# A change to a kernel

A Trainium2 kernel in Tile. Each change is traced through the code before it is run; then its result is given, and at the end why.

## The inputs

From the reference program:

~~~python
D_MODEL = 1024
BATCH = 1
SEQ = 1024
DEPTH = 2
CHUNK = 64
SB_HEADS = 8
SB_HEAD_DIM = D_MODEL // 16
SB_WIDTH = SB_HEADS * SB_HEAD_DIM
SB_BLOCK = 128
HG_HEAD_DIM = D_MODEL // 8
HG_HEADS = 4
HG_WIDTH = HG_HEADS * HG_HEAD_DIM
HG_CHUNK = CHUNK // 4
MIX_WIDTH = SB_WIDTH + HG_WIDTH
IN_WIDTH = 3 * SB_WIDTH + 4 * HG_WIDTH
SPLIT_POINTS = (SB_WIDTH, 2 * SB_WIDTH, 3 * SB_WIDTH,
                3 * SB_WIDTH + HG_WIDTH, 3 * SB_WIDTH + 2 * HG_WIDTH,
                3 * SB_WIDTH + 3 * HG_WIDTH)
CONV_WIDTH = 31
D_FF = 4 * D_MODEL
N_AB = (DEPTH + 1) // 2
N_CONV = DEPTH // 2
RMS_EPS = 1e-6
LN_EPS = 1e-5
kernel_name = "hybrid_stickbreak_hgrn2_conformer_trunk"
_first_inputs = setup_inputs
_narrow_inputs = setup_inputs
~~~

The reference program's inputs, by name, type and shape:

~~~text
x: float32 [1, 1024, 1024]
norm_mix_g: float32 [2, 1024]
norm_ffn_g: float32 [2, 1024]
w_in_ab: float32 [1, 1024, 3584]
w_out_ab: float32 [1, 1024, 1024]
hg_lb_logits: float32 [3, 512]
hg_norm_g: float32 [1, 4, 128]
conv_w_glu: float32 [1, 1024, 2048]
conv_b_glu: float32 [1, 2048]
conv_w_dw: float32 [1, 31, 1024]
conv_b_dw: float32 [1, 1024]
conv_ln_g: float32 [1, 1024]
conv_ln_b: float32 [1, 1024]
conv_w_pw: float32 [1, 1024, 1024]
conv_b_pw: float32 [1, 1024]
w_ff1: float32 [2, 1024, 4096]
w_ff2: float32 [2, 4096, 1024]
final_norm_g: float32 [1024]
~~~

## The kernel

This version passes the check below. Lines that stand in the diff are not repeated here, as marked.

~~~python
from contextlib import ExitStack
import concourse.bass as bass
import concourse.tile as tile
from concourse import mybir
from concourse.masks import make_identity
from concourse._compat import with_exitstack
F32 = mybir.dt.float32
F32R = mybir.dt.float32r
BF16 = mybir.dt.bfloat16
AF = mybir.ActivationFunctionType
ALU = mybir.AluOpType
PSUM = bass.MemoryType.PSUM
P = 128
D = 1024
T = 1024
H = 512
KT = D // P
# ... lines 18 to 23 stand in the diff
V_BGLU, V_DW, V_BDW, V_LNG, V_LNB, V_BPW, V_FIN = 48, 64, 312, 320, 328, 336, 344
NV = 352
@with_exitstack
def kernel_body(
    ctx: ExitStack,
    tc: tile.TileContext,
    xT: bass.AP,
    vecs: bass.AP,
    w_in: bass.AP,
    w_out: bass.AP,
    w_glu: bass.AP,
    w_pw: bass.AP,
    w_ff1: bass.AP,
    w_ff2: bass.AP,
    out: bass.AP,
):
    nc = tc.nc
    PE, ACT, DVE, POOL = nc.tensor, nc.scalar, nc.vector, nc.gpsimd
# ... lines 42 to 48 stand in the diff
    nc.scalar.dma_start(vec, vecs)
    ident = const.tile([P, P], F32, name="ident")
    make_identity(nc, ident)
    ones = const.tile([P, P], F32, name="ones")
    DVE.memset(ones, 1.0)
    nhalf = const.tile([P, 4], F32, name="nhalf")
    POOL.memset(nhalf, -0.5)
    o_dram = [tc.dram_tile([P, T], F32, name=f"o_dram{i}") for i in range(KT)]
    def panel(src, n):
        raw = wp.tile([P, KT * P], F32, tag="wraw", name="wraw", bufs=2)
        nc.sync.dma_start(raw[:, :n], src)
        hl = wp.tile([P, 2, KT * P], F32R, tag="whl", name="whl")
        with tc.high_priority(offset=PRIO):
            ACT.activation(hl[:, 0, :n], raw[:, :n], AF.Copy)
            DVE.tensor_tensor(hl[:, 1, :n], raw[:, :n], hl[:, 0, :n].bitcast(F32), ALU.subtract)
        return hl
    def gemm(ps, hl, mov, koff=0, start=True, stop=True):
        n = len(mov)
        for k in range(n):
            c = slice((k + koff) * P, (k + koff + 1) * P)
            hi, lo = mov[k]
            PE.matmul(ps, hl[:, 0, c], hi, start=start and k == 0, stop=False)
            PE.matmul(ps, hl[:, 0, c], lo, start=False, stop=False)
            PE.matmul(ps, hl[:, 1, c], hi, start=False, stop=stop and k == n - 1)
    def stats(pool, tag, src, count, eps, dst):
        ps = pool.tile([P, H], F32, tag=tag, name="st")
        for c in range(4):
            PE.matmul(ps[:, 2 * c:2 * c + 2], src[:, c * P:(c + 1) * P], ones[:, 0:2],
                      start=True, stop=True, skip_group_check=True)
        m = tp.tile([P, 4], F32, tag="st_m", name="st_m")
        DVE.tensor_scalar(m, ps[:, 0:8:2], 1.0 / count, eps, ALU.mult, ALU.add)
        r = tp.tile([P, 4], F32, tag="st_r", name="st_r")
        POOL.tensor_tensor(r, m, nhalf, ALU.pow)
        t = tp.tile([P, 4], F32, tag="st_t", name="st_t")
        DVE.tensor_tensor(t, r, r, ALU.mult)
        DVE.tensor_tensor(t, t, m, ALU.mult)
        DVE.tensor_scalar(t, t, -0.5, 1.5, ALU.mult, ALU.add)
        DVE.tensor_tensor(r, r, t, ALU.mult)
        pb = pool.tile([P, H], F32, tag=tag, name="stb")
        for c in range(4):
            dg = tp.tile([P, P], F32, tag="st_dg", name="st_dg")
            DVE.tensor_scalar(dg, ident, r[:, c:c + 1], None, ALU.mult)
            PE.matmul(pb[:, c * P:(c + 1) * P], ones, dg, start=True, stop=True, skip_group_check=True)
        ACT.activation(dst, pb, AF.Copy)
    def colsum_sq(src, each=None):
        acc = tp.tile([P, H], F32, tag="acc", name="acc", bufs=1)
        for k in range(KT):
            x = src(k)
            if each is not None:
                each(k, x)
            if k == 0:
                ACT.activation(acc, x, AF.Square)
            else:
                sq = tp.tile([P, H], F32, tag="sq", name="sq")
# ... lines 103 to 111 stand in the diff
    def utile(name):
# ... lines 113 to 134 stand in the diff
    mx = wk.tile([P, 4], F32, name="lbmx")
    ex = wk.tile([P, 3, 4], F32, name="lbex")
    DVE.tensor_tensor(mx, lg[:, 0], lg[:, 1], ALU.max)
    DVE.tensor_tensor(mx, mx, lg[:, 2], ALU.max)
    for r in range(3):
        DVE.tensor_tensor(ex[:, r], lg[:, r], mx, ALU.subtract)
    ACT.activation(ex, ex, AF.Exp)
    DVE.tensor_tensor(mx, ex[:, 0], ex[:, 1], ALU.add)
    DVE.tensor_tensor(mx, mx, ex[:, 2], ALU.add)
    DVE.reciprocal(mx, mx)
    DVE.tensor_tensor(lb, ex[:, 0], mx, ALU.mult)
    DVE.tensor_scalar(lbc, lb, -1.0, 1.0, ALU.mult, ALU.add)
    identb = wk.tile([P, P], BF16, name="identb")
    DVE.tensor_copy(identb, ident)
    negm = wk.tile([P, P], BF16, name="negm")
    POOL.memset(negm, 0.0)
    POOL.affine_select(negm, negm, pattern=[[-1, P]], compare_op=ALU.is_gt, fill=-1e30,
                       base=0, channel_multiplier=1)
    cmask = wk.tile([P, P], F32, name="cmask")
    POOL.memset(cmask, 1.0)
    POOL.affine_select(cmask, cmask, pattern=[[1, P]], compare_op=ALU.is_ge, fill=0.0,
                       base=0, channel_multiplier=-1)
# ... lines 157 to 387 stand in the diff
            ps = pm.tile([P, H], F32, tag="mm", name="mm")
            gemm(ps, hl, u)
            d = hs(hf)(n)
            with tc.high_priority(offset=PRIO):
                if bias is None:
# ... lines 393 to 413 stand in the diff
    cv = ctx.enter_context(tc.tile_pool(name="cv", bufs=1))
    pm2 = ctx.enter_context(tc.tile_pool(name="pm2", bufs=1, space=PSUM))
    def mm():
        return pm2.tile([P, H], F32, tag="mm2", name="mm2", bufs=4)
    def rt():
        return tq.tile([P, H], F32, tag="rbc", name="rbc", bufs=2)
# ... lines 420 to 432 stand in the diff
        for f0 in range(0, FT, GF):
            hid = []
            for f in range(f0, f0 + GF):
                hl = panel(w_ff1[layer, f], D)
                ps = mm()
                gemm(ps, hl, u)
                with tc.high_priority(offset=PRIO):
                    t = tq.tile([P, H], F32, tag="relu", name="relu")
                    ACT.activation(t, ps, AF.Relu)
                    hh = hid_p.tile([P, 2, H], F32R, tag="hid", name="hid")
                    ACT.activation(hh[:, 0], t, AF.Square)
                    s = tq.tile([P, H], F32, tag="sqr", name="sqr")
                    ACT.activation(s, t, AF.Square)
                    DVE.tensor_tensor(hh[:, 1], s, hh[:, 0].bitcast(F32), ALU.subtract)
                hid.append(hh)
                yield
            for n in range(KT):
                hl = panel(w_ff2[layer, n, :, f0 * P:(f0 + GF) * P], GF * P)
                ps = mm()
                gemm(ps, hl, parts(hid))
                d = hs(hf)(n)
                with tc.high_priority(offset=PRIO):
                    DVE.tensor_tensor(d, d, ps, ALU.add)
                yield
    halo = cv.tile([P, KT, HALO], F32, name="halo")
    def glu(hf, u, c):
        hl = panel(w_glu[KT + c], D)
        pg = pm.tile([P, H], F32, tag="mm", name="pg")
        gemm(pg, hl, u)
        hl = panel(w_glu[c], D)
        pa = pm.tile([P, H], F32, tag="mm", name="pa")
        gemm(pa, hl, u)
        a = cv.tile([P, HALO + H], F32, tag="ay", name="a", bufs=9)
        tg = tq.tile([P, H], F32, tag="tg", name="tg", bufs=1)
        with tc.high_priority(offset=PRIO):
            ACT.activation(tg, pg, AF.Sigmoid, bias=vec[:, V_BGLU + KT + c:V_BGLU + KT + c + 1])
            DVE.scalar_tensor_tensor(a[:, HALO:], pa, vec[:, V_BGLU + c:V_BGLU + c + 1], tg, ALU.add, ALU.mult)
            if hf == 0:
                POOL.memset(a[:, :HALO], 0.0)
                POOL.tensor_copy(halo[:, c], a[:, H:H + HALO])
            else:
                POOL.tensor_copy(a[:, :HALO], halo[:, c])
        return a
    def conv(a, c):
        y = cv.tile([P, HALO + H], F32, tag="ay", name="y", bufs=9)
        y = y[:, :H]
        w = lambda j: vec[:, V_DW + c * NTAP + j:V_DW + c * NTAP + j + 1]
        DVE.tensor_scalar(y, a[:, 0:H], w(0), vec[:, V_BDW + c:V_BDW + c + 1], ALU.mult, ALU.add)
        for j in range(1, NTAP):
            DVE.scalar_tensor_tensor(y, a[:, j:j + H], w(j), y, ALU.mult, ALU.add)
        return y
    def ln_silu(ys):
        acc = tp.tile([P, H], F32, tag="acc", name="lacc", bufs=1)
        DVE.tensor_tensor(acc, ys[0], ys[1], ALU.add)
        for c in range(2, KT):
            DVE.tensor_tensor(acc, acc, ys[c], ALU.add)
        ps = pm2.tile([P, H], F32, tag="st", name="mean")
        PE.matmul(ps, ones, acc, start=True, stop=True)
        mu = tp.tile([P, H], F32, tag="sq", name="mu")
        ACT.activation(mu, ps, AF.Copy, scale=1.0 / D)
        for c in range(KT):
            DVE.tensor_tensor(ys[c], ys[c], mu, ALU.subtract)
        r = rt()
        stats(pm2, "st", colsum_sq(lambda c: ys[c]), D, 1e-5, r)
        res = []
        for c in range(KT):
            DVE.tensor_tensor(ys[c], ys[c], r, ALU.mult)
            DVE.tensor_scalar(ys[c], ys[c], vec[:, V_LNG + c:V_LNG + c + 1],
                              vec[:, V_LNB + c:V_LNB + c + 1], ALU.mult, ALU.add)
            sg = tp.tile([P, H], F32, tag="sq", name="sg")
            ACT.activation(sg, ys[c], AF.Sigmoid)
            DVE.tensor_tensor(sg, ys[c], sg, ALU.mult)
            res.append(utile("cu"))
            split(res[c], sg)
        return parts(res)
    def pw(cu, hf):
        project(w_pw, cu, hf, V_BPW)
    def final(hf):
        r = rt()
        src = hs(hf)
        stats(pm2, "st", colsum_sq(src), D, 1e-6, r)
        for k in range(KT):
            o = tq.tile([P, H], F32, tag="sqr", name="fo")
            DVE.scalar_tensor_tensor(o, src(k), vec[:, V_FIN + k:V_FIN + k + 1], r, ALU.mult, ALU.mult)
            nc.scalar.dma_start(out[:, k, hf * H:(hf + 1) * H], o)
    def steps(gen, n=None):
        for _ in range(n if n is not None else 1000):
            if next(gen, gen) is gen:
                break
    def glu_conv(hf, u, gen, skip):
        ys = []
        for c in range(KT):
            a = glu(hf, u, c)
            ys.append(conv(a, c))
            if c >= skip:
                steps(gen, 4)
# ... lines 529 to 535 stand in the diff
    steps(m)
    ug = norm(0, V_MIX + 8)
    m = mlp(0, 1, ub)
    steps(m, 8)
    ys = glu_conv(0, ug, m, 0)
    cu = ln_silu(ys)
    steps(m)
    ug = norm(1, V_MIX + 8)
    pw(cu, 0)
    ua = mlp_norm(1, 0)
    m = mlp(1, 0, ua)
    ys = glu_conv(1, ug, m, 3)
    cu = ln_silu(ys)
    steps(m, 24)
    pw(cu, 1)
    ub = mlp_norm(1, 1)
    steps(m)
    final(0)
    m = mlp(1, 1, ub)
    steps(m)
    final(1)
def _panels(w):
    import numpy as np
    k, n = w.shape
    return np.ascontiguousarray(w.reshape(k // P, P, n // P, P).transpose(2, 1, 0, 3).reshape(n // P, P, k))
def _cols(v):
    import numpy as np
    return np.ascontiguousarray(v.reshape(-1, P).T)
# ... lines 564 to 569 stand in the diff
        _cols(a["conv_b_glu"]), dw, _cols(a["conv_b_dw"]), _cols(a["conv_ln_g"]), _cols(a["conv_ln_b"]),
        _cols(a["conv_b_pw"]), _cols(a["final_norm_g"])], axis=1)
# ... lines 572 to 578 stand in the diff
        "w_ff1": np.stack([_panels(w) for w in a["w_ff1"]]),
        "w_ff2": np.stack([_panels(w) for w in a["w_ff2"]]),
    }
def kernel(**inputs):
    import numpy as np
    import concourse.bacc as _bacc
    import concourse.tile as _tile
    from concourse import mybir as _mybir
    from concourse.bass_utils import run_bass_kernel_spmd as _run
    nc = _bacc.Bacc("TRN2", target_bir_lowering=False, num_devices=1)
    arrays = layout(inputs)
    args = [nc.dram_tensor(k, v.shape, _mybir.dt.from_np(v.dtype), kind="ExternalInput").ap()
            for k, v in arrays.items()]
    args.append(nc.dram_tensor("outT", (P, KT, T), F32, kind="ExternalOutput").ap())
    with _tile.TileContext(nc) as tc:
        kernel_body(tc, *args)
    r = _run(nc, [arrays], core_ids=[0])
    got = r.results[0]["outT"]
    return np.ascontiguousarray(got.transpose(2, 1, 0).reshape(1, T, D))
~~~

## The check

Each version is built for the chip and then run in the instruction-level simulator with its race detector on. The run must end, and the outputs must be finite and agree with the reference within bounds. A version can fail by a data race, a semaphore race, a deadlock, NaN or inf, wrong values, a read of memory that it has not written, or a refusal by the build. The simulator fills memory that was never written with NaN and refuses most reads of bytes that still belong to an earlier tile. Tile gives a tile its slot at its first write; tiles of one tag take their slots in the order in which the code first writes them, while other ready work may be reordered; a deadlock over slots is found when the kernel is built.

## Change 1, to the kernel above

~~~diff
--- before.py
+++ after.py
@@ -18,6 +18,7 @@
 FT = 32
 NTAP = 31
 HALO = NTAP - 1
+WT = 1
 GF = 8
 PRIO = 400
 V_MIX, V_FFN, V_LB, V_HGN = 0, 16, 32, 44
@@ -42,7 +43,7 @@
     const = ctx.enter_context(tc.tile_pool(name="const", bufs=1))
     wp = ctx.enter_context(tc.tile_pool(name="wp", bufs=3))
     up = ctx.enter_context(tc.tile_pool(name="up", bufs=16))
-    hx = ctx.enter_context(tc.tile_pool(name="hx", bufs=8))
+    hx = ctx.enter_context(tc.tile_pool(name="hx", bufs=2 * KT))
     tp = ctx.enter_context(tc.tile_pool(name="tp", bufs=2))
     pm = ctx.enter_context(tc.tile_pool(name="pm", bufs=2, space=PSUM))
     vec = const.tile([P, NV], F32, name="vec")
@@ -103,9 +104,6 @@
                 ACT.activation(sq, x, AF.Square)
                 DVE.tensor_tensor(acc, acc, sq, ALU.add)
         return acc
-    def split_scaled(t, x, g):
-        ACT.activation(t[:, 0], x, AF.Copy, scale=g)
-        DVE.scalar_tensor_tensor(t[:, 1], x, g, t[:, 0].bitcast(F32), ALU.mult, ALU.subtract)
     def split(t, x):
         ACT.activation(t[:, 0], x, AF.Copy)
         DVE.tensor_tensor(t[:, 1], x, t[:, 0].bitcast(F32), ALU.subtract)
@@ -113,22 +111,27 @@
         return up.tile([P, 2, H], F32R, tag="u", name=name)
     def parts(ts):
         return [(t[:, 0], t[:, 1]) for t in ts]
-    def htile(name, dtype=F32):
-        return hx.tile([P, T], dtype, tag="hx", name=name)
+    def htile(name):
+        return hx.tile([P, H], F32, tag="hx", name=name)
+    def scaled(src, gcol, r):
+        us = []
+        for k in range(KT):
+            t = tp.tile([P, H], F32, tag="sq", name="un")
+            DVE.scalar_tensor_tensor(t, src(k), vec[:, gcol + k:gcol + k + 1], r, ALU.mult, ALU.mult)
+            us.append(utile("u"))
+            split(us[k], t)
+        return parts(us)
     s1 = ctx.enter_context(ExitStack())
     wk = s1.enter_context(tc.tile_pool(name="wk", bufs=1))
     pz = s1.enter_context(tc.tile_pool(name="pz", bufs=2, space=PSUM))
-    rmix = htile("rmix")
     u0 = []
     for hf in range(2):
-        us = [utile("u") for _ in range(KT)]
-        def load(k):
-            x = wk.tile([P, T], F32, tag="ke" if k % 5 > 2 else "be", name="xk", bufs=2 if k % 5 > 2 else 3)[:, :H]
-            (nc.scalar if k % 2 else nc.sync).dma_start(x, xT[:, k, hf * H:(hf + 1) * H])
-            return x
-        acc = colsum_sq(load, lambda k, x: split_scaled(us[k], x, vec[:, V_MIX + k:V_MIX + k + 1]))
-        stats(pz, "tr", acc, D, 1e-6, rmix[:, hf * H:(hf + 1) * H])
-        u0.append(parts(us))
+        xs = [htile("xk") for _ in range(KT)]
+        for k in range(KT):
+            (nc.scalar if k % 2 else nc.sync).dma_start(xs[k], xT[:, k, hf * H:(hf + 1) * H])
+        rm = wk.tile([P, H], F32, tag="ot", name="rm", bufs=2)
+        stats(pz, "tr", colsum_sq(lambda k: xs[k]), D, 1e-6, rm)
+        u0.append(scaled(lambda k: xs[k], V_MIX, rm))
     lg = vec[:, V_LB:V_LB + 12].rearrange("p (r h) -> p r h", r=3)
     lb = const.tile([P, 4], F32, name="lb")
     lbc = const.tile([P, 4], F32, name="lbc")
@@ -157,231 +160,220 @@
     cm = cmask.rearrange("p (b s) -> p b s", s=32)
     POOL.affine_select(cm, cm, pattern=[[-32, 4], [0, 32]], compare_op=ALU.is_ge,
                        fill=0.0, base=0, channel_multiplier=1)
-    def panels(ns, order):
-        hls = {}
-        for i, hf in order:
-            if i not in hls:
-                hls[i] = panel(w_in[ns[i]], D)
+    N_QK, N_V, N_F, N_Q, N_I, N_G = 0, 8, 12, 16, 20, 24
+    kl = wk.tile([P, T], F32R, name="kl")
+    vh = {}
+    def v_proj(pr):
+        hl = panel(w_in[N_V + pr], D)
+        for h in range(2):
+            vh[2 * pr + h] = wk.tile([P, KT, P], F32R, tag="vh", name="vh", bufs=3)
+        for hf in range(2):
             ps = pm.tile([P, H], F32, tag="mm", name="mm")
-            gemm(ps, hls[i], u0[hf])
-            yield ns[i], hf, ps, rmix[:, hf * H:(hf + 1) * H]
-    def order(n):
-        return [(i, hf) for i in range(n) for hf in range(2)]
-    def evac(dst, ps, r):
+            gemm(ps, hl, u0[hf])
+            raw = wk.tile([P, H], F32, tag="raw", name="raw", bufs=2)
+            with tc.high_priority(offset=PRIO):
+                ACT.activation(raw, ps, AF.Copy)
+            pt = pz.tile([P, 4, P], F32, tag="tr", name="vtr")
+            for c in range(4):
+                PE.transpose(pt[:, c], raw[:, c * P:(c + 1) * P], ident)
+            for h in range(2):
+                dst = vh[2 * pr + h][:, 4 * hf:4 * hf + 4]
+                hi, lo = dst[:, :, 64 * h:64 * h + 64], dst[:, :, 64 - 64 * h:128 - 64 * h]
+                src = pt[:, :, 64 * h:64 * h + 64]
+                ACT.activation(hi, src, AF.Copy)
+                DVE.tensor_tensor(lo, src, hi.bitcast(F32), ALU.subtract)
+    def qk_proj(hd):
+        qs = wk.tile([P, T], F32R, tag="qs", name="qs", bufs=2)
+        kd = wk.tile([P, T], F32R, tag="kd", name="kd", bufs=2)
+        a, b = (slice(0, 64), slice(64, 128)) if hd % 2 == 0 else (slice(64, 128), slice(0, 64))
+        hl = panel(w_in[N_QK + hd], D)
+        for hf in range(2):
+            tk = slice(hf * H, (hf + 1) * H)
+            ps = pm.tile([P, H], F32, tag="mm", name="mm")
+            gemm(ps, hl, u0[hf])
+            with tc.high_priority(offset=PRIO):
+                ACT.activation(kd[b, tk], ps[b], AF.Copy)
+                ACT.activation(qs[a, tk], ps[a], AF.Copy)
+                DVE.tensor_tensor(kl[a, tk], ps[b], kd[b, tk].bitcast(F32), ALU.subtract)
+                DVE.tensor_tensor(qs[b, tk], ps[a], qs[a, tk].bitcast(F32), ALU.subtract)
+            nc.gpsimd.dma_start(kd[a, tk], kd[b, tk])
+        return qs, kd
+    def attn(hd, hf, qs, kd):
+        rows = slice(0, 64) if hd % 2 == 0 else slice(64, 128)
+        other = slice(64, 128) if hd % 2 == 0 else slice(0, 64)
+        ot = wk.tile([P, H], F32, tag="ot", name="ot", bufs=2)
+        av = pz.tile([P, H], F32, tag="av", name="av")
+        for g in range(2):
+            ws = []
+            for i in (4 * hf + 2 * g, 4 * hf + 2 * g + 1):
+                nk = (i + 1) * P
+                be = wk.tile([P, T], F32, tag="be", name="be", bufs=3)
+                ke = wk.tile([P, T], F32, tag="ke", name="ke", bufs=2)
+                q = slice(i * P, (i + 1) * P)
+                for c0 in range(0, nk, H):
+                    w = min(H, nk - c0)
+                    z = pz.tile([P, H], F32, tag="z", name="z")
+                    PE.matmul(z[:, :w], qs[:, q], kd[:, c0:c0 + w], start=True, stop=False)
+                    if c0 + w == nk:
+                        PE.matmul(z[:, w - P:w], identb, negm, start=False, stop=False,
+                                  skip_group_check=True)
+                    PE.matmul(z[:, :w], qs[rows, q], kl[rows, c0:c0 + w], start=False, stop=True)
+                    ACT.activation(ke[:, c0:c0 + w], z[:, :w], AF.Sigmoid, scale=-0.125)
+                    ACT.activation(be[:, c0:c0 + w], z[:, :w], AF.Sigmoid, scale=0.125)
+                kr = ke[:, 0:nk][:, ::-1]
+                DVE.tensor_tensor_scan(kr, kr, kr, 1.0, ALU.mult, ALU.min)
+                DVE.tensor_tensor(be[:, 0:nk - 1], be[:, 0:nk - 1], ke[:, 1:nk], ALU.mult)
+                ws.append(be)
+            nb = 4 * hf + 2 * g + 2
+            qo = g * 256
+            for b0 in range(nb - 2, -1, -2):
+                pt = pz.tile([P, 2, 256], F32, tag="tr", name="wtr")
+                last = b0 == nb - 2
+                for b in range(2):
+                    for i in range(2):
+                        if last and b == 1 and i == 0:
+                            continue
+                        PE.transpose(pt[:, b, i * P:(i + 1) * P],
+                                     ws[i][:, (b0 + b) * P:(b0 + b + 1) * P], ident)
+                wt = wk.tile([P, 2, 2, 256], F32R, tag="wt", name="wt", bufs=WT)
+                for bs, cs in ([(slice(0, 2), slice(0, 256))] if not last else
+                               [(slice(0, 1), slice(0, 256)), (slice(1, 2), slice(P, 256))]):
+                    ACT.activation(wt[:, 0, bs, cs], pt[:, bs, cs], AF.Copy)
+                    DVE.tensor_tensor(wt[:, 1, bs, cs], pt[:, bs, cs],
+                                      wt[:, 0, bs, cs].bitcast(F32), ALU.subtract)
+                def mul(b, part, start, stop):
+                    o = P if last and b == 1 else 0
+                    PE.matmul(av[:, qo + o:qo + 256], vh[hd][:, b0 + b, :], wt[:, part, b, o:],
+                              start=start, stop=stop, skip_group_check=not (start or stop))
+                mul(0, 0, last, False)
+                mul(1, 0, False, False)
+                mul(1, 1, False, False)
+                mul(0, 1, False, b0 == 0)
+        ACT.activation(ot[rows], av[other], AF.Copy)
+        DVE.tensor_tensor(ot[rows], av[rows], ot[rows], ALU.add)
+        nc.scalar.dma_start(o_dram[hd // 2][rows, hf * H:(hf + 1) * H], ot[rows])
+    two = lambda t: t.rearrange("p (b two) -> p b two", two=2)
+    bc = lambda t, n, s: t.unsqueeze(2).broadcast_to([P, n, s])
+    states = {}
+    def hg_proj(hd, hf, what, hl, t):
+        ps = pm.tile([P, H], F32, tag="mm", name="mm")
+        gemm(ps, hl, u0[hf])
         with tc.high_priority(offset=PRIO):
-            DVE.tensor_tensor(dst, ps, r, ALU.mult)
-    def attn_proj(pr):
-        first = [(0, 0), (1, 0), (2, 0), (0, 1), (1, 1), (2, 1)]
-        qs = wk.tile([P, 2, T], F32R, tag="qs", name="qs")
-        kd = wk.tile([P, 2, T], F32R, tag="kd", name="kd")
-        kl = htile("kl", F32R)
-        vh = wk.tile([P, KT, 2, P], F32R, tag="vh", name="vh")
-        for n, hf, ps, r in panels([pr, 4 + pr, 8 + pr], order(3) if pr else first):
-            tk = slice(hf * H, (hf + 1) * H)
-            raw = wk.tile([P, H], F32, tag="raw", name="raw", bufs=2)
-            evac(raw, ps, r)
-            a, b = slice(0, 64), slice(64, 128)
-            if n < 8:
-                t = qs if n < 4 else kd
-                ACT.activation(t[a, 0, tk], raw[a], AF.Copy)
-                ACT.activation(t[b, 1, tk], raw[b], AF.Copy)
-            if n < 4:
-                DVE.tensor_tensor(qs[b, 0, tk], raw[a], qs[a, 0, tk].bitcast(F32), ALU.subtract)
-                DVE.tensor_tensor(qs[a, 1, tk], raw[b], qs[b, 1, tk].bitcast(F32), ALU.subtract)
-            elif n < 8:
-                nc.gpsimd.dma_start(kd[b, 0, tk], kd[a, 0, tk])
-                nc.gpsimd.dma_start(kd[a, 1, tk], kd[b, 1, tk])
-                DVE.tensor_tensor(kl[a, tk], raw[a], kd[a, 0, tk].bitcast(F32), ALU.subtract)
-                DVE.tensor_tensor(kl[b, tk], raw[b], kd[b, 1, tk].bitcast(F32), ALU.subtract)
+            if what == "f":
+                t["f"] = ff = htile("hf")
+                t["k"] = kk = htile("hk")
+                ACT.activation(ff, ps, AF.Sigmoid)
+                DVE.tensor_scalar(ff, ff, lbc[:, hd:hd + 1], lb[:, hd:hd + 1], ALU.mult, ALU.add)
+                DVE.tensor_scalar(kk, ff, -1.0, 1.0, ALU.mult, ALU.add)
+            elif what == "q":
+                t["q"] = htile("hq")
+                ACT.activation(t["q"], ps, AF.Copy)
+            elif what == "i":
+                raw = wk.tile([P, H], F32, tag="raw", name="raw", bufs=2)
+                ACT.activation(raw, ps, AF.Copy)
             else:
-                pt = pz.tile([P, 4, 2, 64], F32, tag="tr", name="vtr")
-                ptf = pt.rearrange("p c h d -> p c (h d)")
-                for c in range(4):
-                    PE.transpose(ptf[:, c], raw[:, c * P:(c + 1) * P], ident)
-                dst = vh[:, 4 * hf:4 * hf + 4]
-                ACT.activation(dst[:, :, :, 0:64], pt, AF.Copy)
-                DVE.tensor_tensor(dst[:, :, :, 64:128], pt, dst[:, :, :, 0:64].bitcast(F32), ALU.subtract)
-        return qs, kd, kl, vh
-    def attn(pr, hf, qs, kd, kl, vh):
-        if True:
-            ot = wk.tile([P, H], F32, tag="ot", name="ot", bufs=2)
-            for h in range(2):
-                av = pz.tile([P, H], F32, tag="av", name="av")
-                rows = slice(64 * h, 64 * h + 64)
-                for g in range(2):
-                    ws = []
-                    for i in (4 * hf + 2 * g, 4 * hf + 2 * g + 1):
-                        nk = (i + 1) * P
-                        be = wk.tile([P, T], F32, tag="be", name="be", bufs=3)
-                        ke = wk.tile([P, T], F32, tag="ke", name="ke", bufs=2)
-                        q = slice(i * P, (i + 1) * P)
-                        for c0 in range(0, nk, H):
-                            w = min(H, nk - c0)
-                            z = pz.tile([P, H], F32, tag="z", name="z")
-                            PE.matmul(z[:, :w], qs[:, h, q], kd[:, h, c0:c0 + w], start=True, stop=False)
-                            if c0 + w == nk:
-                                PE.matmul(z[:, w - P:w], identb, negm, start=False, stop=False,
-                                          skip_group_check=True)
-                            PE.matmul(z[:, :w], qs[rows, h, q], kl[rows, c0:c0 + w], start=False, stop=True)
-                            ACT.activation(ke[:, c0:c0 + w], z[:, :w], AF.Sigmoid, scale=-0.125)
-                            ACT.activation(be[:, c0:c0 + w], z[:, :w], AF.Sigmoid, scale=0.125)
-                        kr = ke[:, 0:nk][:, ::-1]
-                        DVE.tensor_tensor_scan(kr, kr, kr, 1.0, ALU.mult, ALU.min)
-                        DVE.tensor_tensor(be[:, 0:nk - 1], be[:, 0:nk - 1], ke[:, 1:nk], ALU.mult)
-                        ws.append(be)
-                    nb = 4 * hf + 2 * g + 2
-                    qo = g * 256
-                    for b0 in range(nb - 2, -1, -2):
-                        pt = pz.tile([P, 2, 256], F32, tag="tr", name="wtr")
-                        last = b0 == nb - 2
-                        for b in range(2):
-                            for i in range(2):
-                                if last and b == 1 and i == 0:
-                                    continue
-                                PE.transpose(pt[:, b, i * P:(i + 1) * P],
-                                             ws[i][:, (b0 + b) * P:(b0 + b + 1) * P], ident)
-                        wt = wk.tile([P, 2, 2, 256], F32R, tag="wt", name="wt", bufs=2)
-                        parts = [(slice(0, 2), slice(0, 256))] if not last else \
-                                [(slice(0, 1), slice(0, 256)), (slice(1, 2), slice(P, 256))]
-                        for bs, cs in parts:
-                            ACT.activation(wt[:, 0, bs, cs], pt[:, bs, cs], AF.Copy)
-                            DVE.tensor_tensor(wt[:, 1, bs, cs], pt[:, bs, cs],
-                                              wt[:, 0, bs, cs].bitcast(F32), ALU.subtract)
-                        def mul(b, part, start, stop):
-                            o = P if last and b == 1 else 0
-                            PE.matmul(av[:, qo + o:qo + 256], vh[:, b0 + b, h, :], wt[:, part, b, o:],
-                                      start=start, stop=stop, skip_group_check=not (start or stop))
-                        mul(0, 0, last, False)
-                        mul(1, 0, False, False)
-                        mul(1, 1, False, False)
-                        mul(0, 1, False, b0 == 0)
-                tmp = wk.tile([64, H], F32, tag="avt", name="avt")
-                ACT.activation(tmp, av[64:128], AF.Copy)
-                DVE.tensor_tensor(ot[rows], av[0:64], tmp, ALU.add)
-            nc.scalar.dma_start(o_dram[pr][:, hf * H:(hf + 1) * H], ot)
-    def hg_proj(hd):
-        qd = htile("hq")
-        ff = htile("hf")
-        kk = htile("hk")
+                t["g"] = htile("hg")
+                ACT.activation(t["g"], ps, AF.Sigmoid)
+                DVE.tensor_tensor(t["g"], t["g"], ps, ALU.mult)
+        if what == "i":
+            pt = pz.tile([P, 4, P], F32, tag="tr", name="itr")
+            for c in range(4):
+                PE.transpose(pt[:, c], raw[:, c * P:(c + 1) * P], ident)
+            t["i"] = htile("hi").rearrange("p (c v) -> p c v", c=4)
+            ACT.activation(t["i"], pt, AF.Copy)
+    def hg(hd, hf, t, dst):
+        ff, kk, qd, iv = t["f"], t["k"], t["q"], t["i"]
         pp = htile("hp")
-        iv = htile("hi").rearrange("p (c v) -> p c v", c=KT)
-        gt = htile("hg")
-        for n, hf, ps, r in panels([16 + hd, 12 + hd, 20 + hd, 24 + hd], order(4)):
-            tk = slice(hf * H, (hf + 1) * H)
-            if n < 16:
-                evac(qd[:, tk], ps, r)
-                continue
-            raw = wk.tile([P, H], F32, tag="raw", name="raw", bufs=2)
-            evac(raw, ps, r)
-            if n < 20:
-                ACT.activation(raw, raw, AF.Sigmoid)
-                DVE.tensor_scalar(ff[:, tk], raw, lbc[:, hd:hd + 1], lb[:, hd:hd + 1], ALU.mult, ALU.add)
-                DVE.tensor_scalar(kk[:, tk], ff[:, tk], -1.0, 1.0, ALU.mult, ALU.add)
-            elif n < 24:
-                pt = pz.tile([P, 4, P], F32, tag="tr", name="itr")
-                for c in range(4):
-                    PE.transpose(pt[:, c], raw[:, c * P:(c + 1) * P], ident)
-                ACT.activation(iv[:, 4 * hf:4 * hf + 4], pt, AF.Copy)
-            else:
-                ACT.activation(gt[:, tk], raw, AF.Sigmoid)
-                DVE.tensor_tensor(gt[:, tk], gt[:, tk], raw, ALU.mult)
-        return qd, ff, kk, pp, iv, gt
-    def hg_pre(qd, ff, kk, pp, iv, gt):
         b16 = lambda t: t.rearrange("p (b s) -> p b s", s=16)
         POOL.memset(pp, 0.0)
         DVE.tensor_copy(b16(pp)[:, :, 0], b16(ff)[:, :, 0])
         DVE.memset(b16(ff)[:, :, 0], 0.0)
         DVE.tensor_tensor_scan(pp, ff, pp, 1.0, ALU.mult, ALU.add)
-        tot = wk.tile([P, 64], F32, tag="tot16", name="tot16")
+        tot = wk.tile([P, 32], F32, tag="tot", name="tot")
         DVE.tensor_copy(tot, b16(pp)[:, :, 15])
         DVE.tensor_tensor(qd, qd, pp, ALU.mult)
         DVE.reciprocal(ff, pp)
-        rtot = wk.tile([P, 32], F32, tag="rtot", name="rtot")
+        rtot = wk.tile([P, 16], F32, tag="rtot", name="rtot")
         DVE.tensor_copy(rtot, b16(ff)[:, 0::2, 15])
         DVE.tensor_tensor(ff, ff, kk, ALU.mult)
-        two = lambda t: t.rearrange("p (b two) -> p b two", two=2)
         b32 = lambda t: t.rearrange("p (b two s) -> p b two s", two=2, s=16)
-        bc = lambda t, n, s: t.unsqueeze(2).broadcast_to([P, n, s])
-        DVE.tensor_tensor(b32(qd)[:, :, 0], b32(qd)[:, :, 0], bc(rtot, 32, 16), ALU.mult)
-        DVE.tensor_tensor(b32(ff)[:, :, 0], b32(ff)[:, :, 0], bc(two(tot)[:, :, 0], 32, 16), ALU.mult)
+        DVE.tensor_tensor(b32(qd)[:, :, 0], b32(qd)[:, :, 0], bc(rtot, 16, 16), ALU.mult)
+        DVE.tensor_tensor(b32(ff)[:, :, 0], b32(ff)[:, :, 0], bc(two(tot)[:, :, 0], 16, 16), ALU.mult)
         tots = [tot]
         for lv in range(3):
-            n = 32 >> lv
-            t = wk.tile([P, n], F32, tag=f"tot{n}", name="tot")
-            DVE.tensor_tensor(t, two(tots[-1])[:, :, 0], two(tots[-1])[:, :, 1], ALU.mult)
-            tots.append(t)
-        st = wk.tile([P, P], F32, tag="state", name="state")
-        return st, tots
-    def hg(hd, hf, pre, qd, ff, kk, pp, iv, gt):
-        st, tots = pre
-        tot = tots[0]
-        two = lambda t: t.rearrange("p (b two) -> p b two", two=2)
-        bc = lambda t, n, s: t.unsqueeze(2).broadcast_to([P, n, s])
-        if True:
-            tk = slice(hf * H, (hf + 1) * H)
-            sT = wk.tile([P, 4, P], F32, tag="sT", name="sT")
-            def scores(kt):
-                z = pz.tile([P, 4, P], F32, tag="z", name="zs")
-                for c in range(4):
-                    cc = slice(hf * H + c * P, hf * H + (c + 1) * P)
-                    PE.matmul(z[:, c], kt[:, cc], qd[:, cc], start=True, stop=True, skip_group_check=True)
-                return z
-            z = scores(ff)
-            DVE.tensor_tensor(sT, z, cmask.unsqueeze(1).broadcast_to([P, 4, P]), ALU.mult)
-            tv = two(tot[:, 32 * hf:32 * hf + 32])
-            w32 = lambda t: t[:, tk].rearrange("p (b s) -> p b s", s=32)
-            DVE.tensor_tensor(w32(qd), w32(qd), bc(tv[:, :, 0], 16, 32), ALU.mult)
-            DVE.tensor_tensor(w32(ff), w32(ff), bc(tv[:, :, 1], 16, 32), ALU.mult)
-            for lv in (1, 2):
-                s = 16 << lv
-                z = scores(ff)
-                for b in range(0, P, 2 * s):
-                    ACT.activation(sT[b:b + s, :, b + s:b + 2 * s], z[b:b + s, :, b + s:b + 2 * s], AF.Copy)
-                nb = H // (2 * s)
-                qv = qd[:, tk].rearrange("p (b two s) -> p b two s", two=2, s=s)
-                kv = ff[:, tk].rearrange("p (b two s) -> p b two s", two=2, s=s)
-                tv = two(tots[lv][:, hf * 2 * nb:(hf + 1) * 2 * nb])
-                DVE.tensor_tensor(qv[:, :, 1], qv[:, :, 1], bc(tv[:, :, 0], nb, s), ALU.mult)
-                DVE.tensor_tensor(kv[:, :, 0], kv[:, :, 0], bc(tv[:, :, 1], nb, s), ALU.mult)
-            pt = pz.tile([P, 4, P], F32, tag="tr", name="ktr")
+            n = 16 >> lv
+            x = wk.tile([P, n], F32, tag=f"tot{n}", name="tots")
+            DVE.tensor_tensor(x, two(tots[-1])[:, :, 0], two(tots[-1])[:, :, 1], ALU.mult)
+            tots.append(x)
+        sT = tp.tile([P, H], F32, tag="acc", name="sT", bufs=1).rearrange("p (c q) -> p c q", c=4)
+        def scores():
+            z = pz.tile([P, 4, P], F32, tag="z", name="zs")
             for c in range(4):
-                PE.transpose(pt[:, c], ff[:, hf * H + c * P:hf * H + (c + 1) * P], ident)
-            kn = wk.tile([P, 4, P], F32, tag="kn", name="kn")
-            ACT.activation(kn, pt, AF.Copy)
-            av = pz.tile([P, 4, P], F32, tag="av", name="ho")
-            for c in range(4):
-                ch = 4 * hf + c
-                cc = slice(ch * P, (ch + 1) * P)
-                PE.matmul(av[:, c], iv[:, ch], sT[:, c], start=True, stop=ch == 0)
-                if ch > 0:
-                    PE.matmul(av[:, c], st, qd[:, cc], start=False, stop=True)
-                if ch < 7:
-                    kp = pz.tile([P, P], F32, tag="tr", name="kvp")
-                    PE.matmul(kp, kn[:, c], iv[:, ch], start=True, stop=True)
-                    if ch == 0:
-                        DVE.tensor_copy(st, kp)
-                    else:
-                        DVE.scalar_tensor_tensor(st, st, tots[3][:, ch:ch + 1], kp, ALU.mult, ALU.add)
-            avf = av.rearrange("p c q -> p (c q)")
-            sq = tp.tile([P, H], F32, tag="sq", name="hsq")
-            ACT.activation(sq, avf, AF.Square)
-            rh = wk.tile([P, H], F32, tag="hrh", name="hrh")
-            stats(pz, "tr", sq, P, 1e-6, rh)
-            ot = wk.tile([P, H], F32, tag="ot", name="hot", bufs=2)
-            DVE.scalar_tensor_tensor(ot, avf, vec[:, V_HGN + hd:V_HGN + hd + 1], rh, ALU.mult, ALU.mult)
-            DVE.tensor_tensor(ot, ot, gt[:, tk], ALU.mult)
-            nc.scalar.dma_start(o_dram[4 + hd][:, tk], ot)
-    ht = []
+                cc = slice(c * P, (c + 1) * P)
+                PE.matmul(z[:, c], ff[:, cc], qd[:, cc], start=True, stop=True, skip_group_check=True)
+            return z
+        z = scores()
+        DVE.tensor_tensor(sT, z, cmask.unsqueeze(1).broadcast_to([P, 4, P]), ALU.mult)
+        w32 = lambda t: t.rearrange("p (b s) -> p b s", s=32)
+        DVE.tensor_tensor(w32(qd), w32(qd), bc(two(tot)[:, :, 0], 16, 32), ALU.mult)
+        DVE.tensor_tensor(w32(ff), w32(ff), bc(two(tot)[:, :, 1], 16, 32), ALU.mult)
+        for lv in (1, 2):
+            s = 16 << lv
+            z = scores()
+            for b in range(0, P, 2 * s):
+                ACT.activation(sT[b:b + s, :, b + s:b + 2 * s], z[b:b + s, :, b + s:b + 2 * s], AF.Copy)
+            nb = H // (2 * s)
+            qv = qd.rearrange("p (b two s) -> p b two s", two=2, s=s)
+            kv = ff.rearrange("p (b two s) -> p b two s", two=2, s=s)
+            tv = two(tots[lv])
+            DVE.tensor_tensor(qv[:, :, 1], qv[:, :, 1], bc(tv[:, :, 0], nb, s), ALU.mult)
+            DVE.tensor_tensor(kv[:, :, 0], kv[:, :, 0], bc(tv[:, :, 1], nb, s), ALU.mult)
+        pt = pz.tile([P, 4, P], F32, tag="tr", name="ktr")
+        for c in range(4):
+            PE.transpose(pt[:, c], ff[:, c * P:(c + 1) * P], ident)
+        kn = wk.tile([P, H], F32, tag="raw", name="kn", bufs=2).rearrange("p (c d) -> p c d", c=4)
+        ACT.activation(kn, pt, AF.Copy)
+        n = 4 if hf == 0 else 3
+        kv = pz.tile([P, 4, P], F32, tag="tr", name="kv")
+        for c in range(n):
+            PE.matmul(kv[:, c], kn[:, c], iv[:, c], start=True, stop=True, skip_group_check=True)
+        before = [states[hd]] if hf else [None]
+        st = wk.tile([P, 4, P], F32, tag="state", name="state", bufs=2)
+        for c in range(n):
+            if before[-1] is None:
+                DVE.tensor_copy(st[:, c], kv[:, c])
+            else:
+                DVE.scalar_tensor_tensor(st[:, c], before[-1], tots[3][:, c:c + 1], kv[:, c], ALU.mult, ALU.add)
+            before.append(st[:, c])
+        states[hd] = st[:, 3]
+        av = pz.tile([P, 4, P], F32, tag="av", name="ho")
+        for c in range(4):
+            PE.matmul(av[:, c], iv[:, c], sT[:, c], start=True, stop=before[c] is None)
+            if before[c] is not None:
+                PE.matmul(av[:, c], before[c], qd[:, c * P:(c + 1) * P], start=False, stop=True)
+        avf = av.rearrange("p c q -> p (c q)")
+        sq = tp.tile([P, H], F32, tag="sq", name="hsq")
+        ACT.activation(sq, avf, AF.Square)
+        rh = wk.tile([P, H], F32, tag="ot", name="hrh", bufs=2)
+        stats(pz, "tr", sq, P, 1e-6, rh)
+        DVE.scalar_tensor_tensor(rh, avf, vec[:, V_HGN + hd:V_HGN + hd + 1], rh, ALU.mult, ALU.mult)
+        DVE.tensor_tensor(rh, rh, t["g"], ALU.mult)
+        dst(rh)
+    ht = [[None] * KT, [None] * KT]
     def hs(hf):
-        return lambda k: ht[k][:, hf * H:(hf + 1) * H]
-    def load_o(hf):
-        us = [None] * KT
-        for k in (4, 0, 5, 1, 6, 2, 7, 3):
+        return lambda k: ht[hf][k]
+    def o_out(k, hf):
+        def put(t):
+            nc.scalar.dma_start(o_dram[k][:, hf * H:(hf + 1) * H], t)
+        return put
+    def load_o(hf, ks):
+        us = {}
+        for k in ks:
             raw = wp.tile([P, KT * P], F32, tag="wraw", name="oraw", bufs=2)
             nc.scalar.dma_start(raw[:, :H], o_dram[k][:, hf * H:(hf + 1) * H])
             us[k] = utile("ou")
             split(us[k], raw[:, :H])
-        return parts(us)
+        return us
     def project(w, u, hf, bias=None):
         for n in range(KT):
             hl = panel(w[n], D)
@@ -393,21 +385,47 @@
                     DVE.tensor_tensor(d, d, ps, ALU.add)
                 else:
                     DVE.scalar_tensor_tensor(d, ps, vec[:, bias + n:bias + n + 1], d, ALU.add, ALU.add)
-    def load_x(n):
-        ht.append(htile("ht"))
-        nc.scalar.dma_start(ht[n], xT[:, n])
-    for i in range(4):
-        t = attn_proj(i)
-        attn(i, 0, *t)
-        attn(i, 1, *t)
-        t = hg_proj(i)
-        st = hg_pre(*t)
-        hg(i, 0, st, *t)
-        if i == 3:
-            for k in range(KT):
-                load_x(k)
-            project(w_out, load_o(0), 0)
-        hg(i, 1, st, *t)
+    def load_x(hf):
+        for n in range(KT):
+            ht[hf][n] = htile("ht")
+            nc.scalar.dma_start(ht[hf][n], xT[:, n, hf * H:(hf + 1) * H])
+    NS = {"f": N_F, "q": N_Q, "i": N_I, "g": N_G}
+    qkt = {}
+    def head(hd):
+        qkt[hd] = qk_proj(hd)
+    def attend(hd):
+        attn(hd, 0, *qkt[hd])
+        attn(hd, 1, *qkt[hd])
+    for pr in range(3):
+        v_proj(pr)
+        head(2 * pr)
+        attend(2 * pr)
+        hl, t = {}, ({}, {})
+        for what, hf in (("f", 0), ("q", 0), ("i", 0), ("f", 1), ("q", 1), ("i", 1), ("g", 0), ("g", 1)):
+            if hf == 0:
+                hl[what] = panel(w_in[NS[what] + pr], D)
+            hg_proj(pr, hf, what, hl[what], t[hf])
+        head(2 * pr + 1)
+        hg(pr, 0, t[0], o_out(4 + pr, 0))
+        hg(pr, 1, t[1], o_out(4 + pr, 1))
+        attend(2 * pr + 1)
+    v_proj(3)
+    head(6)
+    attend(6)
+    head(7)
+    attend(7)
+    t = ({}, {})
+    ou = [None, None]
+    for hf in range(2):
+        for what in "fqig":
+            hg_proj(3, hf, what, panel(w_in[NS[what] + 3], D), t[hf])
+    for hf in range(2):
+        ou[hf] = load_o(hf, (0, 1, 2, 4, 5, 6, 3))
+        ou[hf][7] = utile("ou")
+        hg(3, hf, t[hf], lambda x: split(ou[hf][7], x))
+        ou[hf] = parts([ou[hf][k] for k in range(KT)])
+        load_x(hf)
+    project(w_out, ou[0], 0)
     s1.close()
     tq = ctx.enter_context(tc.tile_pool(name="tq", bufs=2))
     hid_p = ctx.enter_context(tc.tile_pool(name="hid", bufs=9))
@@ -420,13 +438,7 @@
     def norm(hf, gcol):
         r = rt()
         stats(pm2, "st", colsum_sq(hs(hf)), D, 1e-6, r)
-        us = []
-        for k in range(KT):
-            t = tp.tile([P, H], F32, tag="sq", name="un")
-            DVE.scalar_tensor_tensor(t, hs(hf)(k), vec[:, gcol + k:gcol + k + 1], r, ALU.mult, ALU.mult)
-            us.append(utile("u"))
-            split(us[k], t)
-        return parts(us)
+        return scaled(hs(hf), gcol, r)
     def mlp_norm(layer, hf):
         return norm(hf, V_FFN + 8 * layer)
     def mlp(layer, hf, u):
@@ -529,7 +541,7 @@
         steps(gen, 4 * skip)
         return ys
     ua = mlp_norm(0, 0)
-    project(w_out, load_o(1), 1)
+    project(w_out, ou[1], 1)
     m = mlp(0, 0, ua)
     steps(m, 16)
     ub = mlp_norm(0, 1)
@@ -564,6 +576,11 @@
 def layout(inputs):
     import numpy as np
     a = {k: np.asarray(v) for k, v in inputs.items()}
+    cols = []
+    for hd in range(8):
+        qk = [np.arange(64) + 64 * hd, np.arange(64) + 512 + 64 * hd]
+        cols += qk if hd % 2 == 0 else qk[::-1]
+    cols = np.concatenate(cols + [np.arange(512) + c for c in (1024, 2048, 1536, 2560, 3072)])
     dw = a["conv_w_dw"][0].T.reshape(KT, P, NTAP).transpose(1, 0, 2).reshape(P, KT * NTAP)
     vecs = np.concatenate([
         _cols(a["norm_mix_g"]), _cols(a["norm_ffn_g"]), _cols(a["hg_lb_logits"]), _cols(a["hg_norm_g"]),
@@ -572,7 +589,7 @@
     return {
         "xT": np.ascontiguousarray(a["x"][0].T.reshape(KT, P, T).transpose(1, 0, 2)),
         "vecs": np.ascontiguousarray(vecs),
-        "w_in": _panels(a["w_in_ab"][0]),
+        "w_in": _panels(a["w_in_ab"][0][:, cols]),
         "w_out": _panels(a["w_out_ab"][0]),
         "w_glu": _panels(a["conv_w_glu"][0]),
         "w_pw": _panels(a["conv_w_pw"][0]),
~~~

### Trace

1. Hunks in order.
 - `WT = 1`.
 - Pool `hx` goes from 8 to `2 * KT` = 16 buffers.
 - `split_scaled` is removed.
 - `htile` becomes [P, H] F32, and `scaled` is added.
 - The prologue loads x into `hx` tiles and puts `rm` in tag `ot`.
 - Attention becomes per-head: `v_proj`, `qk_proj`, `attn`, with tags `qs`, `kd`, `vh` and tile `kl`.
 - HGRN becomes per-half: `hg_proj` and `hg`, with `sT` in `acc`, `kn` in `raw`, `hrh` in `ot`, and `state` with two slots.
 - `ht` becomes two lists, and `load_o` returns a dict.
 - The driver loop is reordered, `norm` calls `scaled`, and `ou[1]` goes to the second `project`.
 - `layout` permutes the columns of `w_in`.

2. Does SBUF grow?
 - `hx` was 8 x 4 KiB and is now 16 x 2 KiB, which is equal.
 - In `wk`, `kl` adds 4 KiB and `vh` goes from 8 to 12. `qs` and `kd` stay at 8 each, as 2 x 4 KiB.
 - `wt` goes from 8 to 4. `sT`, `kn`, `hrh` and `avt` each give back 2. `state` goes from 0.5 to 4.
 - Net: +4 +4 -4 -8 +3.5 = -0.5 KiB, and the `tot` tiles shrink too. There is no growth.
 - PSUM: `pz` has tags `tr`, `z` and `av` at two each, and `pm` has two, so eight banks.

3. Column permutation.
 - Head 0 gives columns 0..63 then 512..575, so q sits on partitions 0..63 and k on 64..127. Head 1 is reversed by `qk[::-1]`.
 - `qk_proj` uses `a` = 0:64 for even heads as the q rows and `b` as the k rows, swapped for odd heads. This matches.
 - The tail is (1024, 2048, 1536, 2560, 3072), giving panels 8 V, 12, 16, 20, 24.
 - The old code treated panel 12 (column 1536) as q and panel 16 (column 2048) as f. Now `N_F` = 12 reads 2048 and `N_Q` = 16 reads 1536. The total is 28 panels = 3584 columns, which agrees.

4. Prologue.
 - The 16 `xk` tiles fill all 16 `hx` slots, and every one is written by a DMA before `colsum_sq` reads it.
 - `rm` is written at the end of `stats` and then read by `scaled`.
 - The result is x*g*r split into hi and lo, so later code needs no `rmix`. No use of `rmix` remains in the printed lines.
 - `u0` holds 16 `u` slots, the eight of each half until that half's last `hg_proj(3, ...)`.

5. `qk_proj`: are all score operand bytes written?
 - `qs[a]` is q hi, `qs[b]` is q lo, `kd[b]` is k hi, and `kd[a]` is its copy by `nc.gpsimd.dma_start(kd[a, tk], kd[b, tk])`.
 - The full matmul gives (qhi + qlo)·khi. The second uses `qs[rows]` and `kl[rows]`, with `rows` equal to `a`, and gives qhi·klo. `kl[a]` is written from `ps[b] - kd[b]`.
 - Each subtraction has one PSUM input and one SBUF input, so the two-PSUM-input rule is not touched, nor the quadrant hazard between two SBUF inputs.
 - The DMA is on the POOL queue, which the Trainium skill's DMA page requires for a cast; a float32r destination counts as one.

6. `kl` is one tile for all heads. Can head 1 overwrite head 0's rows?
 - Head 0 uses partitions 0..63 and head 1 uses 64..127. Head 2 rewrites 0..63 only after `attend(0)` and `attend(1)` in program order, and Tile records that write-after-read.

7. `v_proj`.
 - Head 0 puts hi at columns 0:64 and lo at 64:128. Head 1 puts hi at 64:128 and lo at 0:64.
 - Both halves write chunks 0..3 and 4..7, so all eight chunks exist before any `attend`.
 - Three slots: `v_proj(1)` follows `attend(1)`, so at most two old tiles are pending and their readers all come earlier. No cycle arises.
 - In `attn`, head 0 has `rows` = 0:64 holding hi output and `other` holding lo. `ot[rows]` takes `av[other]` and then adds `av[rows]`. Head 1 mirrors this. Only `ot[rows]` goes to DRAM.

8. `wt` with one slot.
 - For hf=0, g=0: nb=2 and b0=0 only. For hf=1, g=1: nb=8 and b0=6, 4, 2, 0.
 - Each trip's four `mul` calls read `wt` after both writers of that trip, and the next first write waits for them. None of those matmuls needs a later `wt`, so this serialises but does not block forever.
 - On the last block with b=1, columns 0..127 are neither transposed, written nor read, since `o = P`.

9. `av` accumulation.
 - `start` comes only on the `last` block of each g. The PSUM page says it clears the bank's bits but not its data. g=1's start therefore leaves g=0's finished columns 0..255 intact, and columns 256..511 begin by overwrite.

10. `hg_proj` slots.
 - Each half takes f, k, q, i and g, so ten tiles per head, with `hp` making eleven; 16 exist.
 - The next head's ten come after both `hg` calls.
 - In "g", the DVE reads `t["g"]` in SBUF and `ps` in PSUM, which is legal.

11. `hg` shapes on 512 columns.
 - `tot` has 32 entries and `rtot` 16. The broadcast 16x16 matches `b32(qd)[:, :, 0]`.
 - The levels are 16, 8, 4. At lv=1, s=32, nb=8, and `two(tots[1])` is 8 pairs. At lv=2, s=64, nb=4, and `tots[2]` gives 4 pairs.
 - `tots[3]` has 4 entries, one per 128-chunk, indexed by c.
 - Tags `tot`, `tot16`, `tot8` and `tot4` are distinct.

12. Is an unwritten state read?
 - For hf=0, n=4: `before` = [None, st0..st3], and `states[hd]` = st3 is written.
 - For hf=1, n=3: `before` = [st3 old, st0, st1, st2]. st[:,3] and kv[:,3] are unwritten, but `before[c]` for c up to 3 stops at st2, and no later call reads that head's state.
 - c=0 of hf=0 takes the copy path and stops `av` after one matmul. The old and new state tiles fit in two slots.

13. PSUM order in `hg`.
 - `ktr` and `kv` use two `tr` slots. `kn` frees the first, the state updates free the second, and `stats` follows.
 - In `kv` each column range starts separately with nothing accumulating. In `av` each c closes before the next start.
 - `sT` in the single `acc` slot is released after the `av` matmuls. `stats` inside `hg` takes `sq`, not `acc`.

14. Tail.
 - `load_o(0)` takes seven `u` slots once `u0[0]` is finished. Slot eight is first written by `split(ou[hf][7], x)` inside `hg(3, 0)`, then half 1 takes eight, in matching code order. The lambda runs at once, so `hf` is right.
 - o_dram[0..6] have all been written by then. o_dram[7] is never read.
 - `load_x(0)` needs 8 slots beside half 1's five: 13. `load_x(1)` needs `hg(3,1)` done, which precedes it and does not depend on it.
 - `project(w_out, ou[0], 0)` frees eight `u` slots for `ua`, and `project(w_out, ou[1], 1)` frees eight for `ub`.

15. Weighing.
 - No fault was found in indices, slots, banks or operand legality.
 - The riskiest new access is the carried `states[hd]`, closed by `n = 4 if hf == 0 else 3` with `before`.
 - Next is the shared `kl`, closed by the alternating halves.
 - The remaining risk is in builder checks not visible here. The forecast is that the version should pass.

Verdict before the run: it passes the check (chance of passing: 82 in 100).

### Result

The version passed the check.

## Why change 1 passed

A near version deadlocked:

~~~text
DeadlockException: Deadlock detected!
Tile tot_1062 (needed by I-1063, InstTensorTensor from kernel.py::306) is waiting for a slot of tag 'tot16' of pool 'wk' (bufs=1); all of that tag's slots are held by tot16_1053.
Tile mm_1577 (needed by I-1578, InstMatmult from kernel.py::71) is waiting for a slot of tag 'mm' (without tag= or offset=, a tile's tag is its name) of pool 'pm' (bufs=2); all of that tag's slots are held by mm_1498, mm_1534.
Tile whl_1940 (needed by I-1941, InstActivation from kernel.py::63) is waiting for a slot of tag 'whl' (without tag= or offset=, a tile's tag is its name) of pool 'wp' (bufs=3); all of that tag's slots are held by whl_1574, whl_1873, whl_1908.
[cut]
~~~

From that version to this one:

~~~diff
--- before.py
+++ after.py
@@ -290,5 +290,5 @@
         DVE.memset(b16(ff)[:, :, 0], 0.0)
         DVE.tensor_tensor_scan(pp, ff, pp, 1.0, ALU.mult, ALU.add)
-        tot = wk.tile([P, 32], F32, tag="tot16", name="tot16")
+        tot = wk.tile([P, 32], F32, tag="tot", name="tot")
         DVE.tensor_copy(tot, b16(pp)[:, :, 15])
         DVE.tensor_tensor(qd, qd, pp, ALU.mult)
@@ -303,5 +303,5 @@
         for lv in range(3):
             n = 16 >> lv
-            x = wk.tile([P, n], F32, tag=f"tot{n}", name="tot")
+            x = wk.tile([P, n], F32, tag=f"tot{n}", name="tots")
             DVE.tensor_tensor(x, two(tots[-1])[:, :, 0], two(tots[-1])[:, :, 1], ALU.mult)
             tots.append(x)
~~~

The rule comes from the code and the message: a tile's first write waits for a slot of its tag, and in `wk` (`bufs=1`) `tot16` has one.

The place most easily broken is the product chain in `hg`. The base tile is `tot`, 32 wide. At `lv = 0`, `n = 16 >> lv` is 16, so the tag of `x` is `tot16`. That write reads `two(tots[-1])`, which is `tot` itself. Were `tot` tagged `tot16` as well, `x` would wait for a slot that `tot` can give up only after the very instruction writing `x`. `tag="tot"` keeps them apart.

The near version had that tag, and its message names the pair: `tot_1062`, needed by I-1063, an InstTensorTensor, waits for `tot16`, held by `tot16_1053`. The `mm` and `whl` waits are likely knock-on. The differing `name="tots"` does not matter, since the tag is explicit.

The kernel before the change also reused `tot16`: base 64 wide, then `n = 32 >> lv` gave 32, 16, 8. There the colliding tile came at `lv = 1` and read the `tot32` tile, so its write was not itself a reader of the held one. It could likely wait until the second `hg` call's last read of `tot`, since other ready work may be reordered.

On a chip. No chip run of this version is shown, and a pass in the simulator leaves that open.

The trace in hindsight. The forecast was right. Step 11 decided it: "Tags `tot`, `tot16`, `tot8` and `tot4` are distinct" is the fact whose absence deadlocked the near version. It did not ask what a shared tag would do, and step 15 ranked `states[hd]` and `kl` as the risks instead.

Step 10 is false in "with `hp` making eleven": each of the two `hg` calls runs `htile("hp")`, so a head takes twelve `hx` tiles. Sixteen slots still cover it.

The space sum in step 2 recounts to -0.5 KiB. The pass settles for the checker the slot doubts of steps 7, 8, 10, 12 and 14. No step rested on left-out lines; step 15 leaves unseen builder checks open.

To carry over. When a change resizes a chain of tiles whose tags are formatted from a loop value, write out every tag and compare it with fixed tags in the same one-buffer pool. A tile whose first write reads the holder of its only slot can never start.
